# A change to a kernel

A Trainium2 kernel in raw Bass. Each change is traced through the code before it is run; then its result is given, and at the end why.

## The inputs

From the reference program:

~~~python
D_MODEL = 1024
BATCH = 1
SEQ = 256
DEPTH = 4
DEC_BATCH = 8
DEC_SEQ = 8
PAST_LEN = 2048
PAGE_SIZE = 128
N_MIXERS = 3
LAYER_MIXER = tuple(i % N_MIXERS for i in range(DEPTH))
N_RWKV = LAYER_MIXER.count(0)
N_MLA = LAYER_MIXER.count(1)
N_GDN = LAYER_MIXER.count(2)
N_VRES = max(N_RWKV - 1, 0)
NORM_EPS = 1e-6
RW_N = 64
RW_H = D_MODEL // RW_N
RW_DECAY_LORA = 64
RW_A_LORA = 64
RW_V_LORA = 32
RW_G_LORA = 160
RW_LNX_EPS = 64e-5
MLA_H = 16
MLA_NOPE = 64
MLA_ROPE = 32
MLA_V = 64
MLA_Q_LORA = 512
MLA_KV_LORA = 256
MLA_SCALE = (MLA_NOPE + MLA_ROPE) ** -0.5
ROPE_THETA = 10000.0
Q_BLOCK = 128
GDN_QK_H = 8
GDN_V_H = 16
GDN_DK = 128
GDN_DV = 128
GDN_QK_DIM = GDN_QK_H * GDN_DK
GDN_V_DIM = GDN_V_H * GDN_DV
GDN_CONV_DIM = 2 * GDN_QK_DIM + GDN_V_DIM
GDN_IN = GDN_CONV_DIM + GDN_V_DIM + 2 * GDN_V_H
GDN_CONV = 4
GDN_CHUNK = 64
D_FF = 2816
FFN_CONV = 3
kernel_name = 'hybrid_rwkv7_mla_gdn_convffn_step'
~~~

The reference program's inputs, by name, type and shape:

~~~text
x_prompt: float32 [1, 256, 1024]
x_sample: float32 [8, 8, 1024]
state_rwkv_wkv: float32 [2, 8, 16, 64, 64]
state_rwkv_shift: float32 [2, 8, 1024]
cache_mla_latent: float32 [1, 160, 128, 256]
cache_mla_krope: float32 [1, 160, 128, 32]
state_gdn_S: float32 [1, 8, 16, 128, 128]
state_gdn_conv: float32 [1, 8, 3, 4096]
state_ffn_conv: float32 [4, 8, 2, 5632]
page_table: int32 [8, 16]
norm_w: float32 [4, 4, 1024]
rw_mu: float32 [2, 6, 1024]
rw_wrkv: float32 [2, 3, 1024, 1024]
rw_w0: float32 [2, 1024]
rw_w1: float32 [2, 1024, 64]
rw_w2: float32 [2, 64, 1024]
rw_a0: float32 [2, 1024]
rw_a1: float32 [2, 1024, 64]
rw_a2: float32 [2, 64, 1024]
rw_v0: float32 [1, 1024]
rw_v1: float32 [1, 1024, 32]
rw_v2: float32 [1, 32, 1024]
rw_g1: float32 [2, 1024, 160]
rw_g2: float32 [2, 160, 1024]
rw_kk: float32 [2, 1024]
rw_ka: float32 [2, 1024]
rw_rk: float32 [2, 16, 64]
rw_lnx_w: float32 [2, 1024]
rw_lnx_b: float32 [2, 1024]
rw_wo: float32 [2, 1024, 1024]
mla_w_in: float32 [1, 1024, 800]
mla_q_norm: float32 [1, 512]
mla_kv_norm: float32 [1, 256]
mla_w_qb: float32 [1, 512, 1536]
mla_w_uk: float32 [1, 256, 16, 64]
mla_w_uv: float32 [1, 256, 16, 64]
mla_wo: float32 [1, 1024, 1024]
gdn_w_in: float32 [1, 1024, 6176]
gdn_conv_w: float32 [1, 4, 4096]
gdn_a_log: float32 [1, 16]
gdn_dt_bias: float32 [1, 16]
gdn_norm_w: float32 [1, 128]
gdn_wo: float32 [1, 2048, 1024]
ffn_w_up: float32 [4, 1024, 5632]
ffn_conv_w: float32 [4, 3, 5632]
ffn_conv_b: float32 [4, 5632]
ffn_w_down: float32 [4, 2816, 1024]
~~~

## The kernel

This version passes the check below. Parts that the changes do not touch are left out, as marked.

~~~python
from contextlib import ExitStack
import numpy as np
import concourse.bass as bass
from concourse import mybir
F32 = mybir.dt.float32
I32 = mybir.dt.int32
ALU = mybir.AluOpType
ACT = mybir.ActivationFunctionType
AX = mybir.AxisListType
P = 128
D, SEQ, DEC, STEPS = 1024, 256, 8, 8
DEPTH, DFF = 4, 2816
NT = SEQ + DEC * STEPS
MT = D // P
# ... lines 15 to 73 left out
        at, out, off = {}, [], 0
# ... lines 75 to 92 left out
SHARED = {
# ... lines 94 to 133 left out
    "fast_products": "m1 m2 m3 m4 m5 m6 m7 part_done",
# ... lines 135 to 162 left out
    def to(self, name, step, n=1):
# ... lines 164 to 167 left out
    def at(self, name, step):
        return self.sem(SEMAPHORE_OF.get(name, name)), (self.values[name, step] if self.values else 1)
def build(nc, io, values, layers=DEPTH):
    ctx = ExitStack()
    with ctx:
        sig = Signals(nc, ctx, values)
        to, at = sig.to, sig.at
# ... lines 175 to 186 left out
        H = sb("h", [P, MT, NT])
# ... lines 188 to 233 left out
        for l in range(layers):
# ... lines 235 to 278 left out
            for c in range(11):
                for half in range(2):
                    add_weight(("up", l, half, c), io["ffn_w_up"][l], 8, half * DFF + c * 256, half * DFF + c * 256 + 256)
# ... lines 282 to 304 left out
        def pe_first_tiles(pe, q, banks_of, lhsT, done):
# ... lines 306 to 309 left out
            for k in range(MT):
                pe.wait_ge(*at("h_raw", (q, k)))
                for i, ps in enumerate(outs):
                    ins = mm(pe, ps[:, 0:NT], lhsT(i, k), H[:, k, :], k == 0, k == 7)
# ... lines 314 to 319 left out
        def dve_scale_h(dve, q, last):
            dve.wait_ge(*at("rstd", q))
            for m in range(MT):
                dve.wait_ge(*at(*(("h_raw_used", (q, m)) if m < 7 else last)))
                dve.tensor_tensor(H[:, m, :], H[:, m, :], RS[:, 1, :], ALU.mult).then_inc(*to("h", (q, m)))
# ... lines 325 to 360 left out
        def act_pre_norm(act, q):
            for m in range(MT):
                act.wait_ge(*at(*x_step(q, m)))
                if q in DEFERRED:
                    act.activation(H[:, m, :], X[:, m, :], ACT.Copy, scale=par("norm_w", q * 8 + m))\
# ... lines 366 to 368 left out
                else:
                    act_square(act, m, X[:, m, :], ("sq", (q, m)), lambda n: ("sq_summed", (q, n)))
            if q == 0:
                act.wait_ge(*at("eps", 0))
            act_rstd(act, q, 1.0 / D)
        def dve_pre_norm(dve, q):
            dve.wait_ge(*at("rstd", q))
            for m in range(MT):
                dve.scalar_tensor_tensor(out=H[:, m, :], in0=X[:, m, :], scalar=par("norm_w", q * 8 + m),
                                         in1=RS[:, 1, :], op0=ALU.mult, op1=ALU.mult).then_inc(*to("h", (q, m)))
        def act_outputs(act, q, stored=None):
            for m in range(MT):
                act.wait_ge(*at("out_done", (q, m)))
                act_square(act, m, of(("out", q, m))[:, 0:NT], ("sq", (q, m)),
                           lambda n: ("added", (q, max(n, 1))) if n < 7 else ("sq_summed", (q, 7)))
                act.activation(H[:, m, :], of(("out", q, m))[:, 0:NT], ACT.Copy).then_inc(*to("out", (q, m)))
            if stored:
                act.wait_ge(*at(*stored))
            act_rstd(act, q, 1.0 / D)
        def dve_post_norm(dve, q, out=None):
            dve.wait_ge(*at("rstd", q))
            for m in range(MT):
                dve.wait_ge(*at(*(out(m) if out else ("out", (q, m)))))
                dve.scalar_tensor_tensor(out=PS[:, m % 2, :], in0=H[:, m, :], scalar=par("norm_w", q * 8 + m),
                                         in1=RS[:, 1, :], op0=ALU.mult, op1=ALU.mult).then_inc(*to("post", (q, m)))
                dve.wait_ge(*at("post", (q, m)))
                dve.tensor_tensor(X[:, m, :], X[:, m, :], PS[:, m % 2, :], ALU.add).then_inc(*to("x", (q, m)))
        def weight(pe, key):
            i = where[key]
            pe.wait_ge(*at(f"slot{i % NS}", key))
            return i % NS
        def pe_out_as_ready(pe, q, keys, ready, rhs):
            ws = [W[:, weight(pe, key), :] for key in keys]
            outs = [bank(pe, ("out", q, m), ("out", (q, m))) for m in range(2 * len(keys))]
            for n in range(MT):
                pe.wait_ge(*at(*ready(n)))
                for m, ps in enumerate(outs):
                    ins = mm(pe, ps[:, 0:NT], ws[m // 2][:, n * 256 + m % 2 * P:n * 256 + m % 2 * P + P], rhs(n), n == 0, n == MT - 1)
                    if n == MT - 1:
                        ins.then_inc(*to("out_done", (q, m)))
            for c, key in enumerate(keys):
                weight_used[key] = ("out_done", (q, 2 * c + 1))
        def pe_out(pe, q, keys, k, ready, rhs, c0=0):
            for c, slot_keys in enumerate(keys, c0):
                two = len(slot_keys) == 1 and k == 8
                for j in range(2 if two else 1):
                    m = 2 * c + j if two else c
                    ps = bank(pe, ("out", q, m), ("out", (q, m)))
                    n, total = 0, k * len(slot_keys)
                    for key in slot_keys:
                        w = W[:, weight(pe, key), :]
                        for kt in range(k):
                            if c == 0 and j == 0:
                                for step in ready(n):
                                    pe.wait_ge(*at(*step))
                            width = 256 if two else P
                            ins = mm(pe, ps[:, 0:NT], w[:, kt * width + j * P:kt * width + j * P + P], rhs(n),
                                     n == 0, n == total - 1)
                            n += 1
                            if kt == k - 1 and key != slot_keys[-1]:
                                ins.then_inc(*to("half_done", (q, m)))
                                weight_used[key] = ("half_done", (q, m))
                    ins.then_inc(*to("out_done", (q, m)))
                    weight_used[slot_keys[-1]] = ("out_done", (q, m))
        HFF = arena(0, FT, NT)
        CV0 = FT * NT
        CONV = arena(CV0, 2, 336)
        EGATE = arena(CV0 + 2 * 336, 2, 336)
        XP = arena(CV0 + 4 * 336, 4, 344)
        TAIL = arena(CV0 + 4 * 336 + 4 * 344, 792)
        TOUT = arena(CV0 + 4 * 336 + 4 * 344 + 792, 7, P)
        tail_p = TAIL[:, 0:88].rearrange("p (j m) -> p j m", j=2)
        tail_s = TAIL[:, 88:792].rearrange("p (b j m) -> p b j m", b=DEC, j=2)
        HN = NT // 2
        FM0 = CV0 + 4 * 336 + 4 * 344 + 792 + 7 * P
        UMIX = arena(FM0, 4, 4, HN)
        DMIX = [arena(FM0 + 16 * HN + sum(4 * k // 2 * HN for _, k in DOWN_ROWS[:part]), 4, DOWN_ROWS[part][1] // 2, HN)
                for part in range(3)]
        SUM0 = FM0 + 16 * HN + 44 * HN
        NSUM = 4
# ... lines 449 to 455 stand in the diff
        def tile_pairs(key):
            return DOWN_ROWS[key[3]][1] // 2 if key[0] == "down" else 4
        def quarters(key):
            kp = tile_pairs(key)
            w = slot_view(where[key], 2 * kp, 256)
            sums = arena(SUM0 + sum_of[key] % NSUM * 2048, 4, kp, P)
            return [w[:, 0:kp, 0:P], w[:, kp:2 * kp, 0:P], w[:, 0:kp, P:256], w[:, kp:2 * kp, P:256]], [sums[:, i] for i in range(4)]
        def half_sums(eng, key, made):
            (a11, a12, a21, a22), (s1, s2, s3, s4) = quarters(key)
            eng.wait_ge(*at(f"slot{where[key] % NS}", key))
            if sum_of[key] >= NSUM:
                eng.wait_ge(*at(*weight_used[summed[sum_of[key] - NSUM]]))
            eng.tensor_tensor(s1, a21, a22, ALU.add).then_inc(*to(made["m5"], key))
            eng.wait_ge(*at(made["m5"], key))
            eng.tensor_tensor(s2, s1, a11, ALU.add).then_inc(*to(made["m6"], key))
            eng.tensor_tensor(s3, a11, a21, ALU.add).then_inc(*to(made["m7"], key))
            eng.wait_ge(*at(made["m6"], key))
            eng.tensor_tensor(s4, s2, a12, ALU.add).then_inc(*to(made["m3"], key))
        DVE_MIX, POOL_MIX = ("mix1", "mix2", "mix3", "mix4"), ("pmix1", "pmix2", "pmix3", "pmix4")
        def mixes(eng, names, dst, b1, b2, key):
            mix1, mix2, mix3, mix4 = names
            b11, b12, b21, b22 = b1[:, :, 0:HN], b1[:, :, HN:NT], b2[:, :, 0:HN], b2[:, :, HN:NT]
            t1, t2, t3, t4 = dst
            eng.tensor_tensor(t1, b12, b11, ALU.subtract).then_inc(*to(mix1, key))
            eng.tensor_tensor(t3, b12, b22, ALU.subtract).then_inc(*to(mix3, key))
            eng.wait_ge(*at(mix1, key))
            eng.tensor_tensor(t2, b22, t1, ALU.subtract).then_inc(*to(mix2, key))
            eng.wait_ge(*at(mix2, key))
            eng.tensor_tensor(t4, b21, t2, ALU.subtract).then_inc(*to(mix4, key))
        PRODUCTS = ("m1", "m6", "m5", "m7", "m2", "m3", "m4")
        def operands(key, b1, b2, mix):
            (a11, a12, a21, a22), (s1, s2, s3, s4) = quarters(key)
            first, last = slice(0, HN), slice(HN, NT)
            return {"m1": (a11, lambda k: b1[:, k, first]), "m2": (a12, lambda k: b2[:, k, first]),
                    "m3": (s4, lambda k: b2[:, k, last]), "m4": (a22, lambda k: mix[:, 3, k, :]),
                    "m5": (s1, lambda k: mix[:, 0, k, :]), "m6": (s2, lambda k: mix[:, 1, k, :]),
                    "m7": (s3, lambda k: mix[:, 2, k, :])}
        POOL_SUM = {"m6": "s2", "m5": "s1", "m7": "s3", "m3": "s4"}
        UP_MIX = {"m6": "mix2", "m5": "mix1", "m7": "mix3", "m4": "mix4"}
        DOWN_MIX = {"m6": "pmix2", "m5": "pmix1", "m7": "pmix3", "m4": "pmix4"}
        def pe_fast_up(pe, l, c, half):
            key = ("up", l, half, c)
            weight(pe, key)
            ops = operands(key, H[:, 0:4, :], H[:, 4:8, :], UMIX)
            made = {"m1": ("fa", ("c11", key)), "m6": ("fb", ("c12", key)), "m7": ("fd", ("c21", key))}
            place = {"m1": ("fa", 0), "m6": ("fb", 0), "m5": ("fb", 1), "m7": ("fd", 0), "m2": ("fa", 0), "m3": ("fb", 2), "m4": ("fd", 0)}
            read_first = {"m2": "s1c", "m3": "tt", "m4": "c22"}
            for step in PRODUCTS:
                if step in made:
# ... lines 505 to 510 stand in the diff
                    pe.wait_ge(*at(POOL_SUM[step], key))
                if step in UP_MIX and (c, half) == UP[FASTS[0]]:
                    pe.wait_ge(*at(UP_MIX[step], ("up", l)))
                a, b = ops[step]
                for k in range(4):
                    ins = mm(pe, ps, a[:, k, :], b(k), k == 0 and step not in ("m2", "m4"), k == 3)
                ins.then_inc(*to(step, key))
            weight_used[key] = ("m4", key)
        def pe_fast_down(pe, l, c):
            pair = ("down", l, c)
            made = {"m1": ("fa", ("u2", pair)), "m5": ("fb", ("c22", pair)), "m2": ("fc", ("c12", pair)), "m4": ("fd", ("c21", pair))}
            place = {"m1": ("fa", 0), "m6": ("fa", 1), "m5": ("fb", 0), "m7": ("fb", 1), "m2": ("fc", 0), "m3": ("fc", 1), "m4": ("fd", 0)}
            for part, (k0, rows) in enumerate(DOWN_ROWS):
                key, kp = ("down", l, c, part), rows // 2
                weight(pe, key)
                ops = operands(key, HFF[:, k0:k0 + kp, :], HFF[:, k0 + kp:k0 + rows, :], DMIX[part])
                if c == 0:
                    pe.wait_ge(*at("hff", (l, k0 + rows - 1)))
                for step in PRODUCTS:
                    if part == 0 and step in made:
                        bank(pe, (made[step][0], pair), made[step][1])
                    name, i = place[step]
                    ps = of((name, pair))[:, i * HN:i * HN + HN]
                    if step in POOL_SUM:
                        pe.wait_ge(*at(POOL_SUM[step], key))
                    if step in DOWN_MIX and c == 0:
                        pe.wait_ge(*at(DOWN_MIX[step], ("down", l, part, last_mix(part))))
                    a, b = ops[step]
                    for k in range(kp):
                        ins = mm(pe, ps, a[:, k, :], b(k), part == 0 and k == 0 and step in made, part == 2 and k == kp - 1)
                    if part == 2 and step in ("m6", "m7", "m3", "m4"):
                        ins.then_inc(*to(step, pair))
                if part < 2:
                    ins.then_inc(*to("part_done", key))
                weight_used[key] = ("part_done", key) if part < 2 else ("m4", pair)
        MIXED = {2: (0, 0, 2), 3: (0, 2, 4), 6: (1, 0, 2), 7: (1, 2, 4), 9: (2, 0, 1), 10: (2, 1, 3)}
        taps = {}
        def tap_bank(l, n):
            return psum[taps["banks", l][n % 2]][:, 0:336]
        def tap_free(l, n):
            if n < 2:
                return taps["before", l]
            c, half, j, m = order[n - 2]
            return [("hff" if half else "conv", (l, m) if half else (l, 0, m))]
        def last_mix(part):
            return max(c for c, (p, _, _) in MIXED.items() if p == part)
        def ffn_tiles():
            for c in range(11):
                for half in range(2):
                    for j in range(2):
                        yield c, half, j, 2 * c + j
        order = list(ffn_tiles())
        def slot_key(l, s):
            return ("up", l, UP[s][1], UP[s][0])
        def xp_ready(l, n):
            c, half, j, m = order[n]
            if n < 4:
                return [("xp_first", (l, half, m))]
            if n // 2 not in FASTS:
                return [("xp", (l, half, m))]
            return [("c22", slot_key(l, n // 2)), ("c21", slot_key(l, n // 2))] if j else \
                   [("c11", slot_key(l, n // 2)), ("c12", slot_key(l, n // 2))]
        def pe_ffn(pe, l):
            q = 4 * l + 2
            ring = [banks["ring"][(banks["n"] + i) % 8] for i in range(8)]
            banks["ring"], banks["n"] = ring[0:6], 0
            taps["banks", l] = ring[6:8]
            taps["before", l] = [step for b in ring[6:8] for step in banks["free"][b]]
            ws = [W[:, weight(pe, ("up", l, half, 0)), :] for half in range(2)]
            pe_first_tiles(pe, q, [(("up", l, half, m), ("xp_first", (l, half, m))) for _, half, _, m in order[0:4]],
                           lambda i, k: ws[i // 2][:, k * 256 + i % 2 * P:k * 256 + i % 2 * P + P],
                           lambda i: ("up_done", (l, i // 2, i % 2)))
            for half in range(2):
                weight_used[("up", l, half, 0)] = ("up_done", (l, half, 1))
            for n, (c, half, j, m) in enumerate(order):
                if n < 4:
                    continue
                if n // 2 in FASTS:
                    if j == 0:
                        pe_fast_up(pe, l, c, half)
                    continue
                key = ("up", l, half, c)
                w = W[:, weight(pe, key), :]
                ps = bank(pe, ("up", l, half, m), ("xp", (l, half, m)))
                for k in range(MT):
                    if n == 4:
                        pe.wait_ge(*at("h", (q, k)))
                    ins = mm(pe, ps[:, 0:NT], w[:, k * 256 + j * P:k * 256 + j * P + P], H[:, k, :], k == 0, k == 7)
# ... lines 599 to 617 left out
        def act_ffn(act, l):
# ... lines 619 to 661 left out
            states(0)
            states(1)
            for s in range(len(UP) + 1):
                if s >= 1:
                    first_taps(s - 1)
                if s in FASTS:
                    key = slot_key(l, s)
                    act.wait_ge(*at("m1", key))
                    if s - 2 in FASTS:
                        act.wait_ge(*at("u2", slot_key(l, s - 2)))
                    act.activation(S1C[s % 2], of(("fa", key))[:, 0:HN], ACT.Copy).then_inc(*to("s1c", key))
                if s >= 2 and s % 2 == 0:
                    gate_sigmoids(s // 2 - 1)
                if s >= 1:
                    tails(s - 1)
                if 2 <= s < len(UP) and s not in FASTS:
                    for n in (2 * s, 2 * s + 1):
                        c, half, j, m = order[n]
                        for step in conv_users(l, n):
                            act.wait_ge(*at(*step))
                        act.wait_ge(*at("up_done", (l, half, m)))
                        ps = of(("up", l, half, m))
                        act.activation(XP[:, n % 4, 2:258], ps[:, 0:SEQ], ACT.Copy)
                        act.activation(sample_window(n % 4)[:, :, 2:10], sample(ps[:, SEQ:NT]), ACT.Copy)\
                           .then_inc(*to("xp", (l, half, m)))
                if s in FASTS:
                    for step in conv_users(l, 2 * s):
                        act.wait_ge(*at(*step))
                    act.wait_ge(*at("m2", key))
                    act.activation(XP[:, 2 * s % 4, 2:2 + HN], of(("fa", key))[:, 0:HN], ACT.Copy).then_inc(*to("c11", key))
                if 1 <= s < len(UP) - 1:
                    states(s + 1)
            for c in range(4):
                pair = ("down", l, c)
                act.wait_ge(*at("m6", pair))
                act.wait_ge(*at(*(("c11d", ("down", l, c - 2)) if c >= 2 else ("u2", slot_key(l, FASTS[-1])))))
                act.activation(S1C[c % 2], of(("fa", pair))[:, 0:HN], ACT.Copy).then_inc(*to("s1c", pair))
                for j, done in enumerate(("c12", "c21")):
                    act.wait_ge(*at(done, pair))
                    act_square(act, 2 * c + j, H[:, 2 * c + j, :], ("sq", (q + 1, 2 * c + j)),
                               lambda n: ("added", (q + 1, max(n, 1))) if n < 7 else ("sq_summed", (q + 1, 7)))
                if c == 0:
                    for g, n in ((0, 4), (1, 3)):
                        act.wait_ge(*at("tail_turned", (l, g)))
                        act.activation(TOUT[:, 4 * g:4 * g + n, :], of(("tail", l, g))[:, 0:n * P], ACT.Copy)\
                           .then_inc(*to("tail_rows", (l, g)))
                    act.wait_ge(*at("tail_rows", (l, 1)))
                    rows = io["p_ffn_conv"][l, 0].rearrange("j (m p) -> (j m) p", p=P)
                    act.dma_start(rows, TOUT[0:88, 0, :]).then_inc(*to("tail_stored", l, 16))
                    rows = io["s_ffn_conv"][l].rearrange("b j (m p) -> (b j m) p", p=P)
                    for i in range(6):
                        r = min(P, 704 - i * P)
                        act.dma_start(rows[i * P:i * P + r, :], TOUT[0:r, 1 + i, :]).then_inc(*to("tail_stored", l, 16))
            act.wait_ge(*at("tail_stored", l))
            act_rstd(act, q + 1, 1.0 / D)
        def sample_window(s):
            return XP[:, s, 258:338].rearrange("p (b w) -> p b w", b=DEC)
        def conv_users(l, n):
            if n >= 4:
                c, half, j, m = order[n - 4]
                return [("conv", (l, half, m)), ("tail", (l, half, m))]
            return []
        def pool_ffn(pool, l):
            pool.wait_ge(*at("rstd", 4 * l + 2))
            def down_mixes(c):
                part, a, b = MIXED[c]
                k0, kp = DOWN_ROWS[part][0], DOWN_ROWS[part][1] // 2
                pool.wait_ge(*at("hff", (l, 2 * c + 1)))
                mixes(pool, POOL_MIX, [DMIX[part][:, i, a:b] for i in range(4)], HFF[:, k0 + a:k0 + b, :],
                      HFF[:, k0 + kp + a:k0 + kp + b, :], ("down", l, part, c))
            for s in FASTS:
                half_sums(pool, slot_key(l, s), POOL_SUM)
                if s % 2 == 0 and s // 2 - 2 in MIXED:
                    down_mixes(s // 2 - 2)
            down_mixes(9)
            for c in range(4):
                for part in range(3):
                    half_sums(pool, ("down", l, c, part), POOL_SUM)
                    if (c, part) == (0, 1):
                        down_mixes(10)
# ... lines 742 to 747 stand in the diff
                dve.wait_ge(*at("up_done", (l, half, m)))
                ps = of(("up", l, half, m))
# ... lines 750 to 758 stand in the diff
                dve.wait_ge(*at("conv", (l, 1, m)))
                dve.tensor_tensor(tap_bank(l, n), CONV[:, m % 2, :], tap_bank(l, n), ALU.mult).then_inc(*to("gate_gu", (l, m)))
            def gated(n):
                m = order[n][3]
                dve.wait_ge(*at("gate_gu", (l, m)))
                dve.wait_ge(*at("gate_s", (l, m)))
                s, gu = EGATE[:, m % 2, :], tap_bank(l, n)
                dve.tensor_tensor(HFF[:, m, 0:SEQ], gu[:, 0:SEQ], s[:, 0:SEQ], ALU.mult)
                win = [ap[:, 256:336].rearrange("p (b w) -> p b w", b=DEC)[:, :, 2:10] for ap in (gu, s)]
                dve.tensor_tensor(sample(HFF[:, m, SEQ:NT]), win[0], win[1], ALU.mult).then_inc(*to("hff", (l, m)))
            def conv(n):
                c, half, j, m = order[n]
                w = lambda tap: par("ffn_conv_w", (l * 3 + tap) * 44 + half * FT + m)
                dve.wait_ge(*at("tap2", (l, half, m)))
                if half == 0 and m >= 2:
                    dve.wait_ge(*at("gate_e", (l, m - 2)))
                    dve.wait_ge(*at("gate_gu", (l, m - 2)))
                for step in xp_ready(l, n):
                    dve.wait_ge(*at(*step))
                dve.scalar_tensor_tensor(out=tap_bank(l, n), in0=XP[:, n % 4, 1:337], scalar=w(1), in1=tap_bank(l, n),
                                         op0=ALU.mult, op1=ALU.add).then_inc(*to("tap1", (l, half, m)))
                dve.wait_ge(*at("tap1", (l, half, m)))
                dve.scalar_tensor_tensor(out=tap_bank(l, n) if half else CONV[:, m % 2, :], in0=XP[:, n % 4, 0:336], scalar=w(0),
                                         in1=tap_bank(l, n), op0=ALU.mult, op1=ALU.add).then_inc(*to("conv", (l, half, m)))
            def last_half(n, done, key, ps, add, op):
                for step in conv_users(l, n):
                    dve.wait_ge(*at(*step))
                dve.tensor_tensor(XP[:, n % 4, 2 + HN:258], ps[:, 0:SEQ - HN], add[:, 0:SEQ - HN], op)
                dve.tensor_tensor(sample_window(n % 4)[:, :, 2:10], sample(ps[:, SEQ - HN:HN]), sample(add[:, SEQ - HN:HN]), op)\
                   .then_inc(*to(done, key))
            for s in range(1, len(UP) + 1):
                key = slot_key(l, s) if s in FASTS else None
                conv(2 * s - 2)
                conv(2 * s - 1)
                if key:
                    fb, fd = (of((name, key)) for name in ("fb", "fd"))
                    if s - 1 in FASTS:
                        dve.wait_ge(*at("c21", slot_key(l, s - 1)))
                    dve.wait_ge(*at("m5", key))
                    dve.wait_ge(*at("s1c", key))
                    dve.tensor_tensor(U2, fb[:, 0:HN], S1C[s % 2], ALU.subtract).then_inc(*to("u2", key))
                    dve.wait_ge(*at("u2", key))
                    dve.tensor_tensor(TT, fb[:, HN:2 * HN], U2, ALU.add).then_inc(*to("tt", key))
                if s % 2 == 0:
                    gate_product(2 * s - 2)
                    gate_product(2 * s - 1)
                if key:
                    dve.wait_ge(*at("m7", key))
                    dve.wait_ge(*at("tt", key))
                    last_half(2 * s + 1, "c22", key, fd, TT, ALU.add)
                if s % 2 == 0:
                    gated(2 * s - 2)
                    gated(2 * s - 1)
                if key:
                    dve.wait_ge(*at("m3", key))
                    last_half(2 * s, "c12", key, fb[:, 2 * HN:3 * HN], TT, ALU.subtract)
                    dve.wait_ge(*at("m4", key))
                    dve.tensor_tensor(XP[:, (2 * s + 1) % 4, 2:2 + HN], fd[:, 0:HN], U2, ALU.add).then_inc(*to("c21", key))
            for c in range(4):
                pair = ("down", l, c)
                before = ("down", l, c - 1) if c else slot_key(l, FASTS[-1])
                fa, fb, fc, fd = (of((name, pair)) for name in ("fa", "fb", "fc", "fd"))
                dve.wait_ge(*at("c21", before))
                dve.wait_ge(*at("m6", pair))
                dve.wait_ge(*at("s1c", pair))
                dve.tensor_tensor(U2, fa[:, HN:NT], S1C[c % 2], ALU.subtract).then_inc(*to("u2", pair))
                dve.wait_ge(*at("u2", pair))
                dve.wait_ge(*at("m7", pair))
                dve.tensor_tensor(VV, fb[:, HN:NT], U2, ALU.add).then_inc(*to("vv", pair))
                dve.tensor_tensor(TT, fb[:, 0:HN], U2, ALU.add).then_inc(*to("tt", pair))
                dve.wait_ge(*at("vv", pair))
                dve.tensor_tensor(H[:, 2 * c + 1, HN:NT], fb[:, 0:HN], VV, ALU.add).then_inc(*to("c22", pair))
                dve.wait_ge(*at("m3", pair))
                dve.tensor_tensor(H[:, 2 * c, 0:HN], fc[:, 0:HN], S1C[c % 2], ALU.add).then_inc(*to("c11d", pair))
                dve.wait_ge(*at("tt", pair))
                dve.tensor_tensor(H[:, 2 * c, HN:NT], fc[:, HN:NT], TT, ALU.subtract).then_inc(*to("c12", pair))
                dve.wait_ge(*at("m4", pair))
                dve.tensor_tensor(H[:, 2 * c + 1, 0:HN], fd[:, 0:HN], VV, ALU.add).then_inc(*to("c21", pair))
            dve_post_norm(dve, q + 1, lambda m: ("c21" if m % 2 else "c12", ("down", l, m // 2)))
        stage_x = arena(0, 3, D)
# ... lines 839 to 978 left out
        h_flat = H[:, :, :].rearrange("p m t -> p (m t)")
# ... lines 980 to 998 left out
        def pe_rwkv(pe, l):
# ... lines 1000 to 1080 left out
            def bonus(m):
                ps = bank(pe, ("bonus", l, m), ("bonus_v", (l, m)))
                pe.wait_ge(*at("rk", (l, m)))
                mm(pe, ps[:, 0:NT], onesB, H[:, m, :], True, True).then_inc(*to("bonus_summed", (l, m)))
# ... lines 1085 to 1212 left out
        def dve_rwkv(dve, l):
# ... lines 1214 to 1217 left out
            dve.tensor_copy(sho[:, :, 0:1], H[:, :, 255:256])
            dve.tensor_copy(sho[:, :, 1:9], H[:, :, SEQ + 7::8]).then_inc(*to("shift_kept", l))
            dx = block(B7)
            dve.tensor_tensor(dx[:, :, 1:NT], H[:, :, 0:NT - 1], H[:, :, 1:NT], ALU.subtract).then_inc(*to("dx_run", l))
            dve.wait_ge(*at("dx_run", l))
            dve.tensor_scalar(dx[:, :, 0:1], H[:, :, 0:1], -1.0, None, ALU.mult)
# ... lines 1224 to 1226 left out
            dve.tensor_tensor(dx[:, :, SEQ::8], st, H[:, :, SEQ::8], ALU.subtract).then_inc(*to("dx", l))
            dve.wait_ge(*at("dx", l))
            def mix(*inputs):
# ... lines 1230 to 1235 left out
                for k, i in ((k, i) for k in range(MT) for i in inputs):
                    dve.scalar_tensor_tensor(out=block(mix_slot[i])[:, k, :], in0=dx[:, k, :],
                                             scalar=par("rw_mu", (ri * 6 + i) * 8 + k), in1=H[:, k, :],
# ... lines 1239 to 1281 left out
            for m in range(MT):
                ins = dve.tensor_scalar(H[:, m, :], block(BB)[:, m, :], par("rw_ka", ri * 8 + m),
# ... lines 1284 to 1300 left out
            h_rows = H[:, :, :].rearrange("p m t -> p (m t)")
            dve.tensor_tensor(flat(BK), flat(BK), h_rows, ALU.mult).then_inc(*to("k_mod", l))
            def bonus_in(m):
                dve.wait_ge(*at("rkv", (l, 0, m)))
                dve.scalar_tensor_tensor(out=H[:, m, :], in0=block(B10)[:, m, :],
# ... lines 1306 to 1899 left out
        def pe_gdn(pe, l):
# ... lines 1901 to 1904 left out
            def gate_products():
                w = W[:, weight(pe, ("gin", 24)), :]
                for x, name in enumerate(("beta", "dt")):
                    ps = bank(pe, ("gin", name), ("g_e1", 0) if name == "beta" else ("g_t", 0))
                    for k in range(MT):
                        ins = mm(pe, ps[0:16, 0:NT], w[:, k * 32 + 16 * x:k * 32 + 16 * x + 16], H[:, k, :], k == 0, k == 7)
# ... lines 1911 to 1935 left out
            for c in range(2, 24):
                w = W[:, weight(pe, ("gin", c)), :]
                for j in range(2):
                    t = 2 * c + j
                    ps = bank(pe, ("gin", t), ("gxp", t) if t < 32 else ("z_out", t))
                    for k in range(MT):
                        if t == 4:
                            pe.wait_ge(*at("h", (gq, k)))
                        ins = mm(pe, ps[:, 0:NT], w[:, k * 256 + j * P:k * 256 + j * P + P], H[:, k, :], k == 0, k == 7)
# ... lines 1945 to 2046 left out
        def pe_gdn_norm(pe, s, i, which=None):
# ... lines 2048 to 2583 left out
        h_pages = H[:, :, :].rearrange("p m t -> p (m t)").rearrange("p (j c) -> p j c", c=LAT)
# ... lines 2585 to 2587 left out
        h_free = H[:, :, :].rearrange("p m t -> p (m t)")
# ... lines 2589 to 2644 left out
        def pe_mla(pe, l):
# ... lines 2646 to 2651 left out
            for m in range(4, 7):
# ... lines 2653 to 2655 left out
                for k in range(MT):
# ... lines 2657 to 2660 left out
                    ins = mm(pe, ps[:, 0:NT], lhsT, H[:, k, :], k == 0, k == 7)
# ... lines 2662 to 3205 left out
~~~

## The check

Each version is built for the chip and then run in the instruction-level simulator with its race detector on. The run must end, and the outputs must be finite and agree with the reference within bounds. A version can fail by a data race, a semaphore race, a deadlock, NaN or inf, wrong values, a read of memory that it has not written, or a refusal by the build. The simulator fills memory that was never written with NaN and refuses most reads of bytes that still belong to an earlier tile. The race detector takes semaphore waits and drains, with what follows from them, as order. Queue order serves between TensorE's matmuls and transposes, except in the row-tile case below; on another engine it does not order a compute instruction's write after an earlier compute instruction's read, whatever the distance. It also counts as data races, when nothing orders them, two engines on one PSUM bank and 32-partition quadrant, reads included; two matmuls from different row tiles of one tiling mode into one bank and quadrant; and two Pool instructions in which different Q7 cores both read or both write the same 16 partitions, the cores being counted from each operand's start partition. A wait on an engine's compute instruction covers its earlier compute instructions. Most reads of SBUF or PSUM bytes last written under another tensor's name are refused, padding included.

## Change 1, to the kernel above

~~~diff
--- before.py
+++ after.py
@@ -449,7 +449,7 @@
         HALFSUM = SMALL[:, 0:5 * HN].rearrange("p (i t) -> p i t", i=5)
         S1C, U2, TT, VV = [HALFSUM[:, i, :] for i in (0, 1)], HALFSUM[:, 2, :], HALFSUM[:, 3, :], HALFSUM[:, 4, :]
         UP = [(c, half) for c in range(11) for half in range(2)]
-        FASTS = range(3, 22)
+        FASTS = range(2, 22)
         summed = [key for l in range(layers) for key in
                   [("up", l, UP[s][1], UP[s][0]) for s in FASTS] + [("down", l, c, part) for c in range(4) for part in range(3)]]
         sum_of = {key: i for i, key in enumerate(summed)}
@@ -505,6 +505,8 @@
                     bank(pe, (made[step][0], key), made[step][1])
                 if step in read_first:
                     pe.wait_ge(*at(read_first[step], key))
+                if step in ("m1", "m6") and (c, half) == UP[FASTS[0]]:
+                    pe.wait_ge(*at("h", (4 * l + 2, 3 if step == "m1" else 7)))
                 name, i = place[step]
                 ps = of((name, key))[:, i * HN:i * HN + HN]
                 if step in POOL_SUM:
@@ -742,6 +744,9 @@
         def dve_ffn(dve, l):
             q = 4 * l + 2
             dve_scale_h(dve, q, ("up_done", (l, 1, 1)))
+            for m in range(MT):
+                dve.wait_ge(*at("h", (q, m)))
+            mixes(dve, DVE_MIX, [UMIX[:, i] for i in range(4)], H[:, 0:4, :], H[:, 4:8, :], ("up", l))
             dve.memset(XP[:, :, 0:2], 0.0).then_inc(*to("xp_zero", l))
             for n in range(4):
                 c, half, j, m = order[n]
@@ -750,9 +755,6 @@
                 dve.tensor_tensor(XP[:, n, 2:258], ps[:, 0:SEQ], RS[:, 1, 0:SEQ], ALU.mult)
                 dve.tensor_tensor(sample_window(n)[:, :, 2:10], sample(ps[:, SEQ:NT]), sample(RS[:, 1, SEQ:NT]), ALU.mult)\
                    .then_inc(*to("xp_first", (l, half, m)))
-            for m in range(MT):
-                dve.wait_ge(*at("h", (q, m)))
-            mixes(dve, DVE_MIX, [UMIX[:, i] for i in range(4)], H[:, 0:4, :], H[:, 4:8, :], ("up", l))
             dve.wait_ge(*at("xp_zero", l))
             def gate_product(n):
                 m = order[n][3]
~~~

### Trace

1. Hunks in order.
 - `FASTS = range(2, 22)`: chunk s=2, key ("up", l, 0, 1), tiles n=4,5, moves to the seven-product path. This touches the PE ring banks, sum slots, `S1C`, `U2`, `TT` and XP slots 0 and 1.
 - `pe_fast_up`: new PE waits on "h", m=3 before m1 and m=7 before m6, on the first fast chunk only.
 - `dve_ffn`: the "h" waits and `mixes` move from after the four xp_first evacuations to just after `dve_scale_h`; UMIX is written earlier.

2. Does the PE lose its wait for the scaled H? The old `if n == 4: pe.wait_ge(*at("h", (q, k)))` is skipped, since `n // 2 in FASTS` continues first. UP[2] = (1, 0), so the new line fires. m1 reads H[0:4] after h 3. m6, m5 and m7 read UMIX after mix2, mix1 and mix3. m2 and m3 read H[4:8], after the h 7 wait that precedes m6 on the same queue. Every H block read has its wait.

3. Do the moved mixes read or overwrite too early? H[m] is written by `dve_scale_h`, and the loop waits for each h. The skipped waits are the four up_done ones, but `dve_scale_h` already waits for ("up_done", (l, 1, 1)), the last inc in order[0:4]. The PE completes matmuls in order, so all four tiles are done. UMIX's previous FFN readers belong to an earlier layer, before the norm chain. t2 and t4 still wait for mix1 and mix2.

4. XP zeros: the memset still precedes all xp_first instructions on DVE, and the `xp_zero` wait still precedes conv. XP and UMIX are separate arena ranges.

5. Banks. The ring is six long; `unread` takes position 0, the first four tiles use positions 1–4 and the norm takes position 5. At s=2, fa=0, fb=1, fd=2; at s=3 they are 3, 4, 5; at s=4, 0, 1, 2. fb at position 1 needs xp_first(l,0,0) and fd at position 2 needs xp_first(l,0,1), which DVE produces after the mixes and without needing any s=2 product. fb holds 3·HN = 480 fp32 columns, within 512. m2 waits s1c, m3 waits tt, m4 waits c22, so no reader meets a write in its bank. m5's start clears the bits over m6's columns, but m6 is already finished and is not added to again; m2 and m4 accumulate in banks without an intervening start. The helper's body and the ring's restoration are left out.

6. Can s=2 form a cycle? PE: m1, m6, m5, m7, then m2 waits s1c. ACT at s=2: first_taps(1), wait m1, s1c, gate_sigmoids(0), tails(1), wait m2, c11. DVE: conv(2), conv(3), wait m5 and s1c, u2, tt, gate_product, wait m7, c22, gated(2), gated(3), wait m3, c12, wait m4, c21. conv needs tap2, which first_taps presumably gives before ACT waits for m1. gated needs the sigmoids, issued before ACT waits for m2. m4 needs c22, earlier than gated. No back edge appears in the printed order.

7. XP reuse: n=4 and 5 go to slots 0 and 1. ACT's c11 waits `conv_users(l, 4)` = conv and tail of (0,0). `last_half` waits them for n=5 before c22 and n=4 before c12. c21 follows c22's waits. conv(4) reads after c11 and c12, conv(5) after c22 and c21, through `xp_ready`.

8. Scratch. At s=3, `s - 1 in FASTS` now holds and DVE waits c21(s=2) before rewriting U2; TT's last reader c12 is earlier on DVE and covered. At s=4 ACT waits u2(s=2) before S1C[0]. At s=3 S1C[1] was last read by the previous layer's down c=3, before its closing norm. At s=2 itself U2, TT and S1C[0] have only previous-phase users.

9. Pool sums: 20 up keys plus 12 down keys make 32 per layer. `sum_of >= NSUM` waits the product that last used the slot four back, so s=6 waits m4 of s=2. For s=2, `s // 2 - 2` = -1, not in MIXED, so no down mix is added; the others keep their chunks. m4 as weight release also covers Pool's reads, because m3 already waited s4, the last Pool sum of the key.

10. The "xp" branch now never runs: s=2 was its only remaining chunk. The printed waits on xp sit only in the non-fast paths, equally unused. Semaphore values come from a table keyed by step; how it is built is left out. The moved `mixes` stay on DVE, and each fast-path step of s=2 is raised by the same engine as for the other fast chunks, so no new incrementing engine is added to a printed semaphore.

11. Weighing: the riskiest new access is m1's read of H[0:4] at s=2, closed by `pe.wait_ge(*at("h", (4 * l + 2, 3 if step == "m1" else 7)))`. No printed line leaves a fault; the remaining doubt is in the omitted bank and tap code. The forecast is that it passes.

Verdict before the run: it passes the check (chance of passing: 85 in 100).

### Result

The version passed the check. It also gave the right result on a Trainium2 chip.

## Why change 1 passed

A near version failed with a data race:

~~~text
RaceCondition: Single-core race (core 0)
READ(h) without proper synchronization with prior op WRITE(h) which is DVE instruction #462, but this READ is only synchronized with DVE instructions through #461.
Prior Instruction I-27992 : DVE TensorTensor wait:S[h_raw_used]>=1 out=[dt.float32@h_set:[[2560, 128], [1, 320]]] in=[dt.float32@h_set:[[2560, 128], [1, 320]], dt.float32@rstd_set+320:[[640, 128], [1, 320]]] op=AluOpType.mult  update:S[h]++1
[cut]
~~~

From that version to this one:

~~~diff
--- before.py
+++ after.py
@@ -506,4 +506,6 @@
                 if step in read_first:
                     pe.wait_ge(*at(read_first[step], key))
+                if step in ("m1", "m6") and (c, half) == UP[FASTS[0]]:
+                    pe.wait_ge(*at("h", (4 * l + 2, 3 if step == "m1" else 7)))
                 name, i = place[step]
                 ps = of((name, key))[:, i * HN:i * HN + HN]
@@ -743,4 +745,7 @@
             q = 4 * l + 2
             dve_scale_h(dve, q, ("up_done", (l, 1, 1)))
+            for m in range(MT):
+                dve.wait_ge(*at("h", (q, m)))
+            mixes(dve, DVE_MIX, [UMIX[:, i] for i in range(4)], H[:, 0:4, :], H[:, 4:8, :], ("up", l))
             dve.memset(XP[:, :, 0:2], 0.0).then_inc(*to("xp_zero", l))
             for n in range(4):
@@ -751,7 +756,4 @@
                 dve.tensor_tensor(sample_window(n)[:, :, 2:10], sample(ps[:, SEQ:NT]), sample(RS[:, 1, SEQ:NT]), ALU.mult)\
                    .then_inc(*to("xp_first", (l, half, m)))
-            for m in range(MT):
-                dve.wait_ge(*at("h", (q, m)))
-            mixes(dve, DVE_MIX, [UMIX[:, i] for i in range(4)], H[:, 0:4, :], H[:, 4:8, :], ("up", l))
             dve.wait_ge(*at("xp_zero", l))
             def gate_product(n):
~~~

The place most easily broken is the PE's first read of scaled `H`. With `FASTS = range(2, 22)` the tiles n=4 and n=5 take the `pe_fast_up` path and `continue` before `if n == 4: pe.wait_ge(*at("h", (q, k)))`, so that wait is never issued.

The near version lacked a replacement. Its message names a read of `h` against DVE #462, a `TensorTensor` waiting on `h_raw_used` and updating `S[h]`: that is `dve.tensor_tensor(H[:, m, :], H[:, m, :], RS[:, 1, :], ALU.mult)` in `dve_scale_h`. The message prints no reader; the likely one is m1's matmul on `H[:, 0:4, :]`. The read was ordered through #461 only.

In this version `if step in ("m1", "m6") and (c, half) == UP[FASTS[0]]` waits for h 3 before m1 and h 7 before m6. A wait on an engine's compute instruction covers that engine's earlier compute instructions, so these cover m=0..3 and m=0..7, hence m2 and m3 too; m6, m5, m7 and m4 read `UMIX` behind `UP_MIX`. The rule, a write must be ordered before another engine's read by a wait, comes from the check and the message.

Moving `mixes` earlier is likely for speed: the mix waits already protected `UMIX` either way.

The trace in hindsight. Step 2 decided it: it found the skipped `n == 4` wait and the two new waits that replace it. In step 10, "The "xp" branch now never runs: s=2 was its only remaining chunk" is right for `2 <= s < len(UP) and s not in FASTS`, and "The printed waits on xp sit only in the non-fast paths" holds too: `bank(pe, ("up", l, half, m), ("xp", (l, half, m)))` is in the non-fast branch of `pe_ffn`. Recounted: 20 + 12 = 32 sums per layer, 3·160 = 480 columns, slots 0 and 1. Steps 5 and 6 rested partly on left-out `bank` and `first_taps` code, and step 10 on the left-out value table; the pass settles these in simulation, and the chip run separately gave the right result.

To carry over. When a range change moves a loop's first iteration onto another path, list the waits that sat in the skipped branch and check that the new path waits for the same producer before its first read.
